# A change to a kernel

A Trainium2 kernel in Tile. Each change is traced through the code before it is run; then its result is given, and at the end why.

## The inputs

From the reference program:

~~~python
D_MODEL = 1024
BATCH = 1
SEQ = 512
DEPTH = 2
CHUNK = 64
Q_BLOCK = 128
HEAD_DIM = 64
D_MIX = D_MODEL
A_HEADS = 6
A_LEFT_CHUNKS = 8
A_REL_MAX = 128
A_NUM_REL = CHUNK + A_REL_MAX
B_HEADS = 5
IDX_HEADS = 8
IDX_DIM = 32
TOPK_MAX = 256
C_HEADS = 5
C_Q_RANK = 384
C_KV_RANK = 256
C_NOPE = 64
C_ROPE = 32
C_V = 64
D_FF = 2816
ROPE_THETA = 10000.0
EPS = 1e-6
NEG = -1e30
A_W = A_HEADS * HEAD_DIM
B_W = B_HEADS * HEAD_DIM
C_W = C_HEADS * C_V
IN_SIZES = (A_W, A_W, A_W, B_W, B_W, B_W, IDX_HEADS * IDX_DIM, IDX_DIM, IDX_HEADS,
            C_Q_RANK, C_KV_RANK, C_ROPE)
D_IN = 3 * A_W + 3 * B_W + IDX_HEADS * IDX_DIM + IDX_DIM + IDX_HEADS + C_Q_RANK + C_KV_RANK + C_ROPE
DEPTH_2 = 1
N_MEM = 256
FOX_HEADS = D_MODEL // HEAD_DIM
FOX_W = FOX_HEADS * HEAD_DIM
SB_HEADS = D_MODEL // HEAD_DIM
SB_W = SB_HEADS * HEAD_DIM
LRU_W = D_MODEL
LRU_BLOCKS = D_MODEL // HEAD_DIM
LRU_BW = LRU_W // LRU_BLOCKS
LRU_CONV = 4
LRU_C = 8.0
MEM_HEADS = 4
MEM_W = MEM_HEADS * MEM_HD
def setup_inputs(seed=0):
    out = dict(first_inputs(seed))
    for name, value in second_inputs(seed + 1).items():
        if name != "x":
            out[name + "_2"] = value
    return out
def setup_inputs(seed=0):
    import zlib
    import numpy as np
    out = dict(_drawn_inputs(seed))
    spreads = {}
    factors = {'ffn1_norm': 3.017,
     'mix_norm': 2.918,
     'a_rel_bias': 4.658,
     'c_q_norm': 8.0,
     'c_kv_norm': 8.0,
     'ffn2_norm': 3.848,
     'attn_norm_g_2': 6.161,
     'mem_norm_g_2': 8.0,
     'fox_q_norm_g_2': 8.0,
     'fox_k_norm_g_2': 8.0,
     'lru_conv_b_2': 4.781,
     'lru_b_a_2': 46.94,
     'lru_b_x_2': 40.879,
     'mem_q_norm_g_2': 8.0,
     'mem_k_norm_g_2': 8.0,
     'b_gate_2': 29.943,
     'ffn_norm_g_2': 14.202,
     'ffn_conv_b_2': 40.447}
    for name, (base, spread) in spreads.items():
        noise = np.random.default_rng([zlib.crc32(name.encode()), seed]).standard_normal(out[name].shape)
        drawn = base * np.exp(spread * noise) if base else spread * noise
        out[name] = __import__('jax').numpy.asarray(drawn.astype(out[name].dtype))
    for name, factor in factors.items():
        out[name] = (out[name] * factor).astype(out[name].dtype)
    return out
~~~

## The kernel

This version passes the check below. Parts that the changes do not touch are left out, as marked.

~~~python
import numpy as np
from contextlib import ExitStack
import concourse.bass as bass
import concourse.tile as tile
from concourse import mybir
import concourse._compat as _compat
def _warn_once_fixed(msg, *args, **kwargs):
    pass
_compat.warn_once_per_call_stack = _warn_once_fixed
_compat.log.warn_once_per_call_stack = _warn_once_fixed
FT = mybir.dt.float32
FR = mybir.dt.float32r
AF = mybir.ActivationFunctionType
OP = mybir.AluOpType
P = 128
S = 512
D = 1024
KD = 8
DFF = 2816
NF = 22
HALVES = ((0, 12), (12, 22))
DEPTH = 2
NEG = -1e30
EPS = 1e-6
A_H, B_H, C_H = 6, 5, 5
OFF = (0, 128, 384, 768)
SLOTS = {"hs": 8, "ys": 8, "qk": 4, "v": 4, "pt": 6}
PRM = {}
NPRM = 0
def _prm(name, n):
    global NPRM
    PRM[name] = NPRM
    NPRM += n
for _l in range(DEPTH):
    _prm(f"ffn1_{_l}", 8)
    _prm(f"mix_{_l}", 8)
    _prm(f"ffn2_{_l}", 8)
    _prm(f"cq_{_l}", 3)
    _prm(f"ckv_{_l}", 2)
_prm("final", 8)
for _n, _c in (("attn2", 8), ("memn", 8), ("ffnn2", 8), ("fqg", 1), ("fkg", 1), ("cw", 32), ("cb", 8), ("ba", 8),
               ("bx", 8), ("lam", 8), ("mqg", 2), ("mkg", 2), ("bg", 32), ("fcw", 66), ("fcb", 22), ("bf", 1)):
    _prm(_n, _c)
def _cols(W, cols):
    K = W.shape[0]
    return W[:, cols].reshape(K // P, P, len(cols)).transpose(1, 0, 2).reshape(P, -1)
def _tiles(W, n=P):
    K, N = W.shape
    return np.ascontiguousarray(
        W.reshape(K // P, P, N // n, n).transpose(2, 1, 0, 3).reshape(N // n, P, K // P * n))
def _down(W):
    out = []
    for a, b in HALVES:
        g = (b - a) // 2
        h = W[a * P:b * P].reshape(2, g, P, 8, P).transpose(3, 0, 2, 1, 4).reshape(16, P, g * P)
        out.append(np.ascontiguousarray(h))
    return out
def _rot_table(dim, rows):
    inv = (np.float32(10000.0) ** (-np.arange(0, dim, 2, dtype=np.float32) / np.float32(dim))).astype(np.float32)
    ang = (np.arange(S, dtype=np.float32)[None, :] * inv[:, None]).astype(np.float32)
    c, s = np.cos(ang).astype(np.float32), np.sin(ang).astype(np.float32)
    c = np.concatenate([c, c], 0)
    s = np.concatenate([-s, s], 0)
    r = rows // dim
    return np.tile(c, (r, 1)), np.tile(s, (r, 1))
def layout(i):
# ... lines 67 to 77 left out
    for n in ("fox_q_norm_g", "fox_k_norm_g"):
        pc.append(np.tile(j[n], 2)[:, None])
# ... lines 80 to 89 left out
    at = {"fq": 0, "fk": 1024, "fv": 2048, "ff": 3072, "lx": 3088, "lg": 4112, "sq": 5136, "sk": 6160, "sv": 7184,
          "mq": 8208}
# ... lines 92 to 112 left out
    for l in range(DEPTH):
# ... lines 114 to 139 left out
        o[f"wo_{l}"] = _tiles(i["w_out"][l])
        rel = np.clip(ar(P)[:, None] + 384 - ar(S)[None, :], -63, 128) + 63
        o[f"rel_{l}"] = np.ascontiguousarray(i["a_rel_bias"][l][:, rel])
    cb, sb = _rot_table(64, P)
# ... lines 144 to 148 left out
    fold[0:32] = np.tile(e, (1, 4))
    fold[32:64] = np.tile(e, (1, 4))
# ... lines 151 to 154 left out
class Build:
    def __init__(self, ctx, tc, I):
        self.tc, self.nc, self.I = tc, tc.nc, I
        nc = self.nc
        e = ctx.enter_context
        self.hlp = e(tc.tile_pool(name="hlp", bufs=1))
        self.wp = e(tc.tile_pool(name="wp", bufs=3))
        self.xp = e(tc.tile_pool(name="xp", bufs=1))
        self.fp = e(tc.tile_pool(name="fp", bufs=7))
        self.sp = e(tc.tile_pool(name="sp", bufs=2))
        self.cp = e(tc.tile_pool(name="cp", bufs=1))
        self.np_ = e(tc.tile_pool(name="np_", bufs=1))
        self.tp = e(tc.tile_pool(name="tp", bufs=12))
        self.pp = e(tc.tile_pool(name="pp", bufs=8, space=bass.MemoryType.PSUM))
        self.dp = e(tc.tile_pool(name="dp", bufs=1, space=bass.MemoryType.DRAM))
        self.prm = self.cp.tile([P, NPRM], FT, name="prm")
        nc.sync.dma_start(self.prm, I["prm"])
        self.cst = self.cp.tile([P, 2 * P], FT, name="cst")
        nc.sync.dma_start(self.cst, I["cst"])
        self.ident = self.cst[:, :P]
        self.ones = self.cp.tile([P, 1], FT, name="ones")
        nc.vector.memset(self.ones, 1.0)
        self.x = []
        self.wc = 0
        self.pend = []
    def hl(self, tag):
        return self.hlp.tile([P, 2, S], FR, name=tag, bufs=SLOTS[tag])
    def f(self):
        return self.fp.tile([P, S], FT, name="f")
    def mx(self):
        return self.xp.tile([P, S], FT, name="x", bufs=8)
    def ps(self):
        return self.pp.tile([P, S], FT, name="ps")
    def tiny(self, n=1):
        t = self.tp.tile([P, 8], FT, name="tiny")
        return t[:, :n]
    def g(self, name, k=0):
        c = PRM[name] + k
        return self.prm[:, c:c + 1]
    def load_x(self):
        for k in range(KD):
            t = self.mx()
            self.nc.sync.dma_start(t, self.I["xT"][k])
            self.x.append(t)
    def weights(self, ap, n):
        nc = self.nc
        raw = self.wp.tile([P, 1024], FT, name="raw", bufs=2)
        h = self.wp.tile([P, 1024], FR, name="wh", bufs=4)
        lo = self.wp.tile([P, 1024], FR, name="wl", bufs=4)
        nc.sync.dma_start(raw[:, :n], ap)
        nc.scalar.activation(h[:, :n], raw[:, :n], AF.Copy)
        self.wc += 1
        e = nc.vector if self.wc % 2 else nc.gpsimd
        e.tensor_sub(lo[:, :n], raw[:, :n], h[:, :n].bitcast(FT))
        return h, lo
    def split(self, dst, src, rows=slice(0, P), cols=slice(0, S), eng=None):
        nc = self.nc
        nc.scalar.activation(dst[rows, 0, cols], src, AF.Copy)
        (eng or nc.vector).tensor_sub(dst[rows, 1, cols], src, dst[rows, 0, cols].bitcast(FT))
    def mm3(self, out, wh, wl, xh, xl, start, stop):
        mm = self.nc.tensor.matmul
        mm(out, wh, xh, start=start, stop=False)
        mm(out, wh, xl, start=False, stop=False)
        mm(out, wl, xh, start=False, stop=stop)
    def proj(self, out, w, hs, off=0, m=P, stride=None, start=True, stop=True):
        wh, wl = w
        stride = stride or m
        n = len(hs)
        for k, h in enumerate(hs):
            c = slice(k * stride + off, k * stride + off + m)
            self.mm3(out, wh[:, c], wl[:, c], h[:, 0, :], h[:, 1, :], start and k == 0, stop and k == n - 1)
    def rstd(self, xs, d):
        nc = self.nc
        acc = None
        for k, x in enumerate(xs):
            q = self.f()
            nc.scalar.activation(q, x, AF.Square)
            if acc is None:
                acc = q
            else:
                nc.gpsimd.tensor_add(acc, acc, q)
        pt = self.ps()
        for t in range(4):
            nc.tensor.matmul(pt[:, t:t + 1], acc[:, t * P:(t + 1) * P], self.ones[:, 0:1], start=True, stop=True)
        m, y = self.tiny(4), self.np_.tile([P, 4], FT, name="rc", bufs=3)
        nc.vector.tensor_scalar(m, pt[:, 0:4], 1.0 / d, EPS, op0=OP.mult, op1=OP.add)
        self.rsqrt(y, m, 4)
        pb = self.ps()
        for t in range(4):
            nc.tensor.transpose(pb[:, t * P:(t + 1) * P], y[:, t:t + 1].to_broadcast([P, P]), self.ident)
        rb = self.np_.tile([P, S], FT, name="rb", bufs=2)
        nc.scalar.activation(rb, pb, AF.Copy)
        return rb, y
    def rsqrt(self, y, m, n):
        nc = self.nc
        e = self.tiny(n)
        nc.vector.memset(e, -0.5)
        nc.gpsimd.tensor_tensor(y, m, e, op=OP.pow)
        t = self.tiny(n)
        for _ in range(1):
            nc.vector.tensor_mul(t, y, y)
            nc.vector.tensor_mul(t, t, m)
            nc.vector.tensor_scalar(t, t, -0.5, 1.5, op0=OP.mult, op1=OP.add)
            nc.vector.tensor_mul(y, y, t)
    def scaled(self, x, g, tag="hs"):
        nc = self.nc
        t = self.hl(tag)
        nc.scalar.activation(t[:, 0, :], x, AF.Copy, scale=g)
        nc.vector.scalar_tensor_tensor(t[:, 1, :], x, g, t[:, 0, :].bitcast(FT), op0=OP.mult, op1=OP.subtract)
        return t
    def norm(self, name, spill=False):
        hs = [self.scaled(self.x[k], self.g(name, k)) for k in range(KD)]
        rb, rc = self.rstd(self.x, D)
        if spill:
            self.xd = self.dp.tile([KD, P, S], FT, name="xd", bufs=2)
            for k in range(KD):
                self.nc.sync.dma_start(self.xd[k], self.x[k])
        return hs, rb, rc
    def add_back(self, n, po):
        t = self.f()
        self.nc.sync.dma_start(t, self.xd[n])
        self.x[n] = self.mx()
        self.nc.vector.tensor_add(self.x[n], t, po)
    def hidden_tag(self, n):
        return "ys" if n < 8 else "qk" if n < 12 else "v" if n < 16 else "pt"
    def ffn(self, f, l):
        nc, I = self.nc, self.I
        hs, rb, _ = self.norm(f"ffn{f}_{l}")
        for half, (a, b) in enumerate(HALVES):
            hid = []
            for n in range(a, b):
# ... lines 286 to 296 left out
                nc.vector.tensor_mul(u, u, ga)
                t = self.hl(self.hidden_tag(n))
                self.split(t, u)
                hid.append(t)
            kg = (b - a) // 2
            wd = I[f"wd{f}{'ab'[half]}_{l}"]
            for n in range(KD):
                po = self.ps()
                for q in range(2):
                    w = self.weights(wd[2 * n + q], kg * P)
                    self.proj(po, w, hid[q * kg:(q + 1) * kg], start=q == 0, stop=q == 1)
                nc.vector.scalar_tensor_tensor(self.x[n], po, 0.5, self.x[n], op0=OP.mult, op1=OP.add)
    def head(self, q, k, rows, bias, v, sub, y, mask=None, tmp=None):
        nc = self.nc
        st = self.sp.tile([P, 1280], FT, name="st")
        for i in range(4):
            n = (i + 1) * P
            c = slice(OFF[i], OFF[i] + n)
            ps = self.ps()
            t = slice(i * P, (i + 1) * P)
            self.mm3(ps[:, :n], q[rows, 0, t], q[rows, 1, t], k[rows, 0, :n], k[rows, 1, :n], True,
                     mask is None)
            if mask is not None:
                nc.tensor.matmul(ps[:, t], self.idb, mask, start=False, stop=True)
            mn, sm = self.tiny(), self.tiny()
            nc.vector.tensor_tensor_reduce(st[:, c], ps[:, :n], bias(i), -1.0, 3e38, OP.add, OP.min, mn)
            nc.scalar.activation(st[:, c], st[:, c], AF.Exp, bias=mn, scale=-1.0, accum_out=sm)
            nc.vector.reciprocal(sm, sm)
            nc.gpsimd.tensor_scalar(st[:, c], st[:, c], sm, 0.0, op0=OP.mult, op1=OP.add)
        self.mix_values(st, v, sub, y, tmp)
    def stick(self, q, k, rows, v, sub, y, tmp):
        nc = self.nc
        st = self.sp.tile([P, 1280], FT, name="st")
        for i in range(4):
            n = (i + 1) * P
            ps = self.ps()
            t = slice(i * P, (i + 1) * P)
            self.mm3(ps[:, :n], q[rows, 0, t], q[rows, 1, t], k[rows, 0, :n], k[rows, 1, :n], True, False)
            nc.tensor.matmul(ps[:, t], self.idb, self.sbm, start=False, stop=True)
            r = self.f()
            o = OFF[i]
            nc.scalar.activation(r[:, :n], ps[:, :n], AF.Sigmoid, scale=-1.0)
            nc.scalar.activation(st[:, o:o + n], ps[:, :n], AF.Sigmoid)
            b = r[:, :n][:, ::-1]
            nc.vector.tensor_tensor_scan(b, b, b, 1.0, op0=OP.mult, op1=OP.min)
            nc.gpsimd.tensor_mul(st[:, o:o + n - 1], st[:, o:o + n - 1], r[:, 1:n])
        self.mix_values(st, v, sub, y, tmp)
    def mix_values(self, st, v, sub, y, tmp):
        nc = self.nc
        po = self.ps()
        for j in range(4):
            pt = self.ps()
            for i in range(j, 4):
                nc.tensor.transpose(pt[:, i * P:(i + 1) * P], st[:, OFF[i] + j * P:OFF[i] + (j + 1) * P], self.ident)
            w = self.hl("pt") if j != 3 else w1
            if j == 1:
                w1 = w
            c = slice(j * P, S)
            self.split(w, pt[:, c], cols=self.packed(j))
            self.pv(po, v, j, sub, w, c, j == 0, j == 3)
        self.fold(po, y, tmp)
    def packed(self, j):
        return slice(0, P) if j == 3 else slice(j * P, S)
    def vview(self, v):
        return v.rearrange("p a b -> p (a b)").rearrange("p (j h x d) -> p j h x d", j=4, h=2, x=2)
    def pv(self, po, v, j, sub, w, c, start, stop):
        va = v.rearrange("p a b -> p (a b)")
        o = j * 256 + sub * P
        b = self.packed(j)
        self.nc.tensor.matmul(po[:, c], va[:, o:o + P], w[:, 0, b], start=start, stop=False)
        self.nc.tensor.matmul(po[:, c], va[:, o:o + P], w[:, 1, b], start=False, stop=stop)
    def fold(self, po, y, tmp):
        t = self.f() if tmp is None else tmp
        self.nc.scalar.activation(t[0:64], po[64:128], AF.Copy)
        self.nc.vector.tensor_add(y, po[0:64], t[0:64])
    def values(self, ps, vs, t, rc, heads, off=0):
        nc = self.nc
        for p, v in enumerate(vs):
            nh = min(2, heads - 2 * p)
            src = ps[:, off + p * P:off + p * P + nh * 64].rearrange("p (h d) -> p h d", d=64)
            vv = self.vview(v)
            nc.scalar.activation(vv[:, t, :nh, 0, :], src, AF.Copy, scale=rc)
            nc.vector.scalar_tensor_tensor(vv[:, t, :nh, 1, :], src, rc, self.vview(v.bitcast(FT))[:, t, :nh, 0, :],
                                           op0=OP.mult, op1=OP.subtract)
    def tokens(self, hs, ws, wn, kg, n, done, nt=4):
        K = len(hs)
        for t in range(nt):
            out = self.ps()
            c = slice(t * P, (t + 1) * P)
            for k in range(K):
                wh, wl = ws[k // kg]
                o = (k % kg) * wn
                self.mm3(out[:, :n], hs[k][:, 0, c], hs[k][:, 1, c], wh[:, o:o + n], wl[:, o:o + n],
                         k == 0, k == K - 1)
            done(t, out)
    def rope(self, ps, rb, scale, tab, r, rows=slice(0, P), tag="qk", src=None):
        nc = self.nc
        f, g = self.f(), self.f()
        src = src or rows
        nc.vector.scalar_tensor_tensor(f[rows], ps[src], scale, rb[src], op0=OP.mult, op1=OP.mult)
        n = rows.stop
        for a in range(0, n, 2 * r):
# ... lines 399 to 405 left out
        return t
    def plain(self, ps, rb, scale):
        nc = self.nc
        f = self.f()
        nc.vector.scalar_tensor_tensor(f, ps, scale, rb, op0=OP.mult, op1=OP.mult)
        t = self.hl("qk")
        self.split(t, f, eng=nc.gpsimd)
        return t
    def table(self, k):
        t = self.mx()
        self.nc.sync.dma_start(t, self.I["tabs"][k])
        return t
    def out_tile(self, y):
        t = self.hl("ys")
        self.split(t, y, eng=self.nc.gpsimd)
        return t
    def mix(self, l):
        nc, I = self.nc, self.I
        hs, rb, rc = self.norm(f"mix_{l}", spill=True)
# ... lines 425 to 428 left out
        win = I[f"win_{l}"]
        def tile_of(n):
            w = self.weights(win[n], D)
            ps = self.ps()
            self.proj(ps, w, hs)
            return ps
        yslots = {}
        def yout(head):
            t, s = divmod(head, 2)
            if t // 2 not in yslots:
                yslots[t // 2] = self.hlp.tile([P, 2, S], FT, name="ys", bufs=SLOTS["ys"])
            return yslots[t // 2][64 * s:64 * s + 64, t % 2, :]
        qi = [self.rope(tile_of(n), rb, 1.0, (ci, si), 16, tag="pt") for n in range(2)]
        ps = tile_of(2)
        f = self.f()
        nc.vector.tensor_mul(f, ps, rb)
# ... lines 445 to 447 left out
        nc.tensor.matmul(pr[:96], self.cst[64:128, P:P + 96], f[64:128], start=True, stop=True)
        ki, kr = self.hl("pt"), self.mx()
        self.split(ki, pk)
        nc.scalar.activation(kr[64:96], pr[64:96], AF.Copy)
        wh, wl = self.weights(I[f"wiw_{l}"], 64)
        pw = self.ps()
        for t in range(4):
            c = slice(t * P, (t + 1) * P)
            for k in range(KD):
                self.mm3(pw[:, 8 * t:8 * t + 8], hs[k][:, 0, c], hs[k][:, 1, c], wh[:, 8 * k:8 * k + 8],
                         wl[:, 8 * k:8 * k + 8], k == 0, k == KD - 1)
        iw = self.np_.tile([P, 4, 16], FT, name="iw")[:, :, :8]
        for t in range(4):
            nc.vector.tensor_scalar(iw[:, t, :], pw[:, 8 * t:8 * t + 8], rc[:, t:t + 1], 0.0625, op0=OP.mult, op1=OP.mult)
        sel = [None] + [self.mx() for _ in range(3)]
        for i in range(1, 4):
            n = (i + 1) * P
            t = slice(i * P, (i + 1) * P)
            sc = sel[i][:, :n]
            for h in range(8):
                r = slice(32 * (h % 4), 32 * (h % 4) + 32)
                q = qi[h // 4]
                ps = self.ps()
                self.mm3(ps[:, :n], q[r, 0, t], q[r, 1, t], ki[r, 0, :n], ki[r, 1, :n], True, True)
                e = self.f()
                nc.scalar.activation(e[:, :n], ps[:, :n], AF.Relu)
                if h:
                    nc.vector.scalar_tensor_tensor(sc, e[:, :n], iw[:, i, h:h + 1], sc, op0=OP.mult, op1=OP.add)
                else:
                    nc.vector.tensor_scalar(sc, e[:, :n], iw[:, i, h:h + 1], None, op0=OP.mult)
            nc.vector.memset(sc[0:64, n - 64:n], NEG)
        lat = []
        for n in range(5):
            ps = tile_of(3 + n)
            f = self.f()
            nc.vector.tensor_mul(f, ps, rb)
            lat.append(f)
        cq = [self.scaled(lat[n], self.g(f"cq_{l}", n), "ys") for n in range(3)]
        ckv = [self.scaled(lat[3 + n], self.g(f"ckv_{l}", n), "ys") for n in range(2)]
        rq, _ = self.rstd(lat[:3], 384)
        rk, rkc = self.rstd(lat[3:], 256)
        mq = self.mx()
        nc.vector.tensor_scalar(mq[0:64], rq[0:64], 96.0 ** -0.5, None, op0=OP.mult)
        nc.vector.scalar_tensor_tensor(mq[64:128], rq[64:128], 96.0 ** -0.5, tk[64:128], op0=OP.mult, op1=OP.mult)
        wkn = self.weights(I[f"wukv_{l}"][0], 640)
        wv = self.weights(I[f"wukv_{l}"][1], 640)
        cv = [self.hl("v") for _ in range(3)]
        self.tokens(ckv, [wv], 320, 2, 320, lambda t, p: self.values(p, cv, t, rkc[:, t:t + 1], C_H))
        for p in range(3):
            m = P if p < 2 else 64
            pkn = self.ps()
            self.proj(pkn[:m], wkn, ckv, off=p * P, m=m, stride=320)
            for s in range(2 if p < 2 else 1):
                h = 2 * p + s
                k = self.hl("qk")
                f = self.f()
                a = slice(64 * s, 64 * s + 64)
                nc.vector.tensor_mul(f[0:64], pkn[a], rk[a])
                nc.sync.dma_start(f[64:96], kr[64:96])
                self.split(k, f[0:96], rows=slice(0, 96), eng=nc.gpsimd)
                w = self.weights(I[f"wuq_{l}"][h], 384)
                pq = self.ps()
                self.proj(pq, w, cq)
                f, g = self.f(), self.f()
                nc.vector.tensor_mul(f, pq, mq)
                nc.scalar.activation(g[64:96], f[96:128], AF.Copy)
                nc.vector.tensor_add(f[64:96], f[64:96], g[64:96])
                q = self.hl("qk")
                self.split(q, f[0:96], rows=slice(0, 96), eng=nc.gpsimd)
                self.head(q, k, slice(0, 96), lambda i: dmask[:, S - (i + 1) * P:], cv[p], s, yout(11 + h))
        wa = [self.weights(I[f"wav_{l}"][g], 768) for g in range(4)]
        av = [self.hl("ys") for _ in range(3)]
        self.tokens(hs, wa, 384, 2, 384, lambda t, p: self.values(p, av, t, rc[:, t:t + 1], A_H))
        for p in range(3):
            q = self.plain(tile_of(8 + 2 * p), rb, 0.125)
            k = self.plain(tile_of(9 + 2 * p), rb, 1.0)
            for s in range(2):
                bt = self.f()
                nc.sync.dma_start(bt, I[f"rel_{l}"][2 * p + s])
                nc.gpsimd.memset(bt[0:64, 448:512], NEG)
                self.head(q, k, slice(64 * s, 64 * s + 64), lambda i: bt[:, S - (i + 1) * P:], av[p], s, yout(2 * p + s))
        cb, sb = self.table(0), self.table(1)
        wb = [self.weights(I[f"wbv_{l}"][g], 640) for g in range(4)]
        bv = [self.hl("v") for _ in range(3)]
        self.tokens(hs, wb, 320, 2, 320, lambda t, p: self.values(p, bv, t, rc[:, t:t + 1], B_H))
        for i in range(1, 4):
            sc = sel[i][:, :(i + 1) * P]
            for _ in range(16):
                m8 = self.tiny(8)
                nc.vector.max(m8, sc)
                nc.vector.match_replace(sc, m8, sc, -3e38)
            nc.vector.tensor_scalar(sc, sc, -2e38, NEG, op0=OP.is_gt, op1=OP.mult)
        for p in range(3):
            r = slice(0, P if p < 2 else 64)
            psq = tile_of(14 + 2 * p)
            q = self.rope(psq, rb, 0.125, (cb, sb), 32, r)
            if p < 2:
                k = self.rope(tile_of(15 + 2 * p), rb, 1.0, (cb, sb), 32, r)
            else:
                k = self.rope(psq, rb, 1.0, (cb, sb), 32, r, src=slice(64, 128))
            for s in range(2 if p < 2 else 1):
                self.head(q, k, slice(64 * s, 64 * s + 64),
                          lambda i: sel[i][:, :(i + 1) * P] if i else dmask[:, 384:],
                          bv[p], s, yout(6 + 2 * p + s))
        ys = [self.hl("hs") for _ in range(KD)]
        order = (0, 1, 2, 6, 7, 3, 4, 5)
        for k in order:
            self.split(ys[k], yslots[k // 2][:, k % 2, :])
        po = {}
        w = {}
        def part(n, ks):
            if n not in po:
                w[n] = self.weights(I[f"wo_{l}"][n], D)
                po[n] = self.ps()
            for k in ks:
                c = slice(k * P, (k + 1) * P)
                self.mm3(po[n], w[n][0][:, c], w[n][1][:, c], ys[k][:, 0, :], ys[k][:, 1, :], k == 0, k == 5)
        for n in range(3):
            part(n, order[:-1])
# ... lines 567 to 572 left out
    def final(self):
        nc = self.nc
        rb, _ = self.rstd(self.x, D)
        for k in range(KD):
            nc.vector.scalar_tensor_tensor(self.x[k], self.x[k], self.g("final", k), rb, op0=OP.mult, op1=OP.mult)
    def consts2(self):
        nc = self.nc
        BF = mybir.dt.bfloat16
        c = self.cp
        self.bones = c.tile([P, 2], FT, name="bones")
# ... lines 583 to 585 left out
        self.idb = c.tile([P, P], BF, name="idb")
# ... lines 587 to 591 left out
        self.sbm = c.tile([P, P], BF, name="sbm")
# ... lines 593 to 596 left out
        self.fxm = c.tile([P, P], BF, name="fxm")
        nc.vector.tensor_copy(self.fxm, t[:, P:2 * P])
        self.lru_c = c.tile([P, 8], FT, name="lru_c")
        lam = self.prm[:, PRM["lam"]:PRM["lam"] + 8]
        e = self.tiny(8)
        nc.scalar.activation(e, lam, AF.Abs)
        nc.scalar.activation(e, e, AF.Exp, scale=-1.0)
        nc.scalar.activation(e, e, AF.Ln, bias=self.ones[:, 0:1])
        m = self.tiny(8)
        nc.vector.tensor_scalar(m, lam, -1.0, 0.0, op0=OP.mult, op1=OP.max)
        nc.vector.tensor_add(m, m, e)
        nc.vector.tensor_scalar(self.lru_c, m, -8.0, None, op0=OP.mult)
        self.gq8 = c.tile([P, 3], FT, name="gq8")
        nc.vector.tensor_scalar(self.gq8[:, 0:1], self.g("fqg"), 0.125, None, op0=OP.mult)
        nc.vector.tensor_scalar(self.gq8[:, 1:3], self.prm[:, PRM["mqg"]:PRM["mqg"] + 2], -0.0625, None, op0=OP.mult)
        self.mixed = [self.mx() for k in range(KD)]
    def col_rms(self, fs, sel, d, n):
        nc = self.nc
        nt = fs[0].shape[-1] // P
        pt = self.ps()
        acc = None
        for f in fs:
            q = self.f()[:, :nt * P]
            nc.scalar.activation(q, f, AF.Square)
            if acc is None:
                acc = q
            else:
                nc.gpsimd.tensor_add(acc, acc, q)
        for t in range(nt):
            nc.tensor.matmul(pt[:, n * t:n * t + n], acc[:, t * P:(t + 1) * P], sel, start=True, stop=True)
        m, y = self.tiny(nt * n), self.np_.tile([P, 8], FT, name="cr", bufs=4)[:, :nt * n]
        nc.vector.tensor_scalar(m, pt[:, :nt * n], 1.0 / d, EPS, op0=OP.mult, op1=OP.add)
        self.rsqrt(y, m, nt * n)
        return y
    def col_bcast(self, y, n, nt=4):
        nc = self.nc
        pb = self.ps()
        if n > 1:
            w = self.f()
            nc.vector.tensor_copy(w.rearrange("p (a d) -> p a d", d=P // n)[:, :nt * n],
                                  y.unsqueeze(2).to_broadcast([P, nt * n, P // n]))
        for t in range(nt):
            src = w[:, t * P:(t + 1) * P] if n > 1 else y[:, t:t + 1].to_broadcast([P, P])
            nc.tensor.transpose(pb[:, t * P:(t + 1) * P], src, self.ident)
        return pb
    def qknorm(self, ps, rb, gain):
        nc = self.nc
        f = self.f()
        nc.vector.tensor_mul(f, ps, rb)
        y = self.col_rms([f], self.bones, 64, 2)
        pb = self.col_bcast(y, 2)
        nc.vector.scalar_tensor_tensor(f, pb, gain, f, op0=OP.mult, op1=OP.mult)
        t = self.hl("qk")
        self.split(t, f, eng=nc.gpsimd)
        return t
    def vgroup(self, hs, name, grp, rc):
        w = [self.weights(self.I[name][2 * grp + q], 1024) for q in range(2)]
        vs = [self.hl("v") for _ in range(2)]
        self.tokens(hs, w, 256, 4, 256, lambda t, p: self.values(p, vs, t, rc[:, t:t + 1], 4))
        return vs
    def branch(self, n, ys, hs, rb):
        nc, I = self.nc, self.I
        for d in range(KD):
# ... lines 660 to 675 left out
    def conv(self, out, x, taps, b):
        nc = self.nc
        n = len(taps)
        nc.vector.tensor_scalar(out, x, taps[n - 1], b, op0=OP.mult, op1=OP.add)
        for d in range(1, n):
            nc.vector.scalar_tensor_tensor(out[:, d:], x[:, :S - d], taps[n - 1 - d], out[:, d:],
                                           op0=OP.mult, op1=OP.add)
    def ring(self, name, i):
        return self.rings[name][i % len(self.rings[name])]
    def fox(self, hs, rb, rc):
        nc, I = self.nc, self.I
# ... lines 687 to 703 left out
        dc = self.dp.tile([16, S], FT, name="dc")
        nc.sync.dma_start(dc, cum)
        fq = self.np_.tile([P, 4, 16], FT, name="iw")
        nc.scalar.activation(fq.rearrange("p a b -> p (a b)"), pq[:, :64], AF.Copy)
        ys = []
# ... lines 709 to 722 left out
                def bias(i):
                    t = self.ring("bt", i)
                    n = (i + 1) * P
                    nc.gpsimd.tensor_scalar(t[:, :n], fb[:, :n], -1.0, fq[:, i, h:h + 1], op0=OP.mult, op1=OP.add)
                    return t[:, :n]
# ... lines 728 to 731 left out
    def lru(self, hs, rb, rc):
        nc, I = self.nc, self.I
        wa = self.weights(I["w2la_"], D)
        wx = self.weights(I["w2lx_"], D)
        ys = []
        for d in range(KD):
# ... lines 738 to 771 left out
            nc.gpsimd.tensor_mul(v, v, u)
            nc.scalar.activation(v, v, AF.Tanh, scale=float(np.sqrt(2 / np.pi)))
            nc.vector.scalar_tensor_tensor(u, v, 1.0, u, op0=OP.add, op1=OP.mult)
            nc.vector.scalar_tensor_tensor(u, u, 0.5, xc, op0=OP.mult, op1=OP.mult)
            ys.append(self.out_tile(u))
        self.branch(1, ys, hs, rb)
    def sb(self, hs, rb, rc):
        nc, I = self.nc, self.I
        ys = []
        for p in range(8):
            if p % 2 == 0:
                vs = self.vgroup(hs, "w2sv", p // 2, rc)
            qk = []
            for nm, scale in (("w2sq", 0.125), ("w2sk", 1.0)):
                w = self.weights(I[nm][p], D)
                ps = self.ps()
                self.proj(ps, w, hs)
                qk.append(self.plain(ps, rb, scale))
            y = self.ring("y", p)
            for s in range(2):
                self.stick(qk[0], qk[1], slice(64 * s, 64 * s + 64), vs[p % 2], s, y[64 * s:64 * s + 64],
                           self.ring("fold", s))
            ys.append(self.out_tile(y))
        self.branch(2, ys, hs, rb)
    def memkv(self):
        nc, I = self.nc, self.I
        M = 256
        xs = []
        for k in range(0, KD, 2):
            t = self.f()
            nc.sync.dma_start(t.rearrange("p (a b) -> p a b", a=2), I["memT"][k:k + 2].rearrange("a p b -> p a b"))
            xs += [t[:, :M], t[:, M:]]
        hs = []
        for k in range(KD):
            if k % 2 == 0:
                t = self.hl("qk")
            o = slice((k % 2) * M, (k % 2) * M + M)
            g = self.g("memn", k)
            nc.scalar.activation(t[:, 0, o], xs[k], AF.Copy, scale=g)
            nc.vector.scalar_tensor_tensor(t[:, 1, o], xs[k], g, t[:, 0, o].bitcast(FT), op0=OP.mult, op1=OP.subtract)
            hs.append(t[:, :, o])
        y = self.col_rms(xs, self.ones[:, 0:1], D, 1)
        pb = self.col_bcast(y, 1, 2)
        rb = self.f()
        nc.scalar.activation(rb[:, :M], pb[:, :M], AF.Copy)
        mk = []
        for h in range(4):
            fs = []
            for d in range(2):
                w = self.weights(I["w2mk"][2 * h + d], D)
                ps = self.ps()
                self.proj(ps[:, :M], w, hs)
                f = self.f()[:, :M]
                nc.vector.tensor_mul(f, ps[:, :M], rb[:, :M])
                fs.append(f)
            yk = self.col_rms(fs, self.ones[:, 0:1], 256, 1)
            pb = self.col_bcast(yk, 1, 2)
            t = self.hl("v")
            for d in range(2):
                nc.vector.scalar_tensor_tensor(fs[d], pb[:, :M], self.g("mkg", d), fs[d], op0=OP.mult, op1=OP.mult)
                self.split(t, fs[d], cols=slice(d * M, d * M + M))
            mk.append(t)
        mv = []
        for c in range(2):
            ws = [self.weights(I["w2mv"][4 * c + g], 1024) for g in range(4)]
            ps = [self.ps() for _ in range(2)]
            for k in range(KD):
                wh, wl = ws[k // 2]
                o = slice((k % 2) * 512, (k % 2) * 512 + 512)
                for t in range(2):
                    a = slice(t * P, (t + 1) * P)
                    self.mm3(ps[t], hs[k][:, 0, a], hs[k][:, 1, a], wh[:, o], wl[:, o], k == 0, k == KD - 1)
            row = []
            for t in range(2):
                v = self.hl("pt")
                nc.scalar.activation(v[:, 0, :], ps[t], AF.Copy, scale=y[:, t:t + 1])
                nc.vector.scalar_tensor_tensor(v[:, 1, :], ps[t], y[:, t:t + 1], v[:, 0, :].bitcast(FT),
                                               op0=OP.mult, op1=OP.subtract)
                row.append(v)
            mv.append(row)
        self.mk, self.mv = mk, mv
    def mem(self, hs, rb, rc):
        nc, I = self.nc, self.I
        M = 256
        ys = []
        for h in range(4):
            fs = []
            for d in range(2):
                w = self.weights(I["w2mq"][2 * h + d], D)
# ... lines 861 to 863 left out
                nc.vector.tensor_mul(f, ps, rb)
                fs.append(f)
            yq = self.col_rms(fs, self.ones[:, 0:1], 256, 1)
            pb = self.col_bcast(yq, 1)
            qs = []
            for d in range(2):
                nc.vector.scalar_tensor_tensor(fs[d], pb, self.gq8[:, 1 + d:2 + d], fs[d], op0=OP.mult, op1=OP.mult)
                t = self.hl("qk")
                self.split(t, fs[d], eng=nc.gpsimd)
                qs.append(t)
            st = self.sp.tile([P, 1280], FT, name="st")
            for i in range(4):
                ps = self.ps()
                t = slice(i * P, (i + 1) * P)
                for d in range(2):
                    o = slice(d * M, d * M + M)
                    k = self.mk[h]
                    self.mm3(ps[:, :M], qs[d][:, 0, t], qs[d][:, 1, t], k[:, 0, o], k[:, 1, o], d == 0, d == 1)
                mn, sm = self.tiny(), self.tiny()
                nc.vector.tensor_reduce(mn, ps[:, :M], axis=mybir.AxisListType.X, op=OP.min)
                c = slice(i * M, i * M + M)
                nc.scalar.activation(st[:, c], ps[:, :M], AF.Exp, bias=mn, scale=-1.0, accum_out=sm)
                nc.vector.reciprocal(sm, sm)
                nc.gpsimd.tensor_scalar(st[:, c], st[:, c], sm, 0.0, op0=OP.mult, op1=OP.add)
            W = []
            for t in range(2):
                pt = self.ps()
                for i in range(4):
                    nc.tensor.transpose(pt[:, i * P:(i + 1) * P], st[:, i * M + t * P:i * M + (t + 1) * P], self.ident)
                w = self.hl("pt")
                self.split(w, pt)
                W.append(w)
            for d in range(2):
                po = self.ps()
                o = (h % 2) * M + d * P
                for t in range(2):
                    v = self.mv[h // 2][t]
                    self.mm3(po, v[:, 0, o:o + P], v[:, 1, o:o + P], W[t][:, 0, :], W[t][:, 1, :], t == 0, t == 1)
                y = self.hl("ys")
                self.split(y, po)
                ys.append(y)
        self.branch(3, ys, hs, rb)
    def block2(self, which="mem,fox,lru,sb", norm=False):
        nc = self.nc
# ... lines 908 to 910 left out
        self.md = self.dp.tile([KD, P, S], FT, name="md")
        if norm:
            self.final()
        hs, rb, rc = self.norm("attn2", spill=True)
        if "mem" in which:
            self.memkv()
        self.rings = {n: [self.mx() for _ in range(2)] for n in ("bt", "fb", "y", "fold")}
        for n in which:
            getattr(self, n)(hs, rb, rc)
        ms = []
        for k in range(KD):
            m = self.f()
            nc.sync.dma_start(m, self.md[k])
            t = self.hl("ys")
            self.split(t, m)
            ms.append(t)
# ... lines 927 to 932 left out
        nc, I = self.nc, self.I
        hs, rb, _ = self.norm("ffnn2")
# ... lines 935 to 961 left out
FULL = (("ffn", 1, 0), ("mix", 0), ("ffn", 2, 0), ("ffn", 1, 1), ("mix", 1), ("ffn", 2, 1), ("block2", "mem,fox,lru,sb", True),
        ("ffn2",))
def body(ctx, tc, I, O, stages=FULL):
    b = Build(ctx, tc, I)
    b.load_x()
    for st in stages:
        getattr(b, st[0])(*st[1:])
    for k in range(KD):
        tc.nc.sync.dma_start(O["out"][k], b.x[k])
def kernel(**inputs):
# ... lines 972 to 974 left out
    arrays, I = {}, {}
    for name, a in layout(inputs).items():
        arrays[f"in_{name}_dram"] = a
        I[name] = nc.dram_tensor(f"in_{name}_dram", a.shape, FT, kind="ExternalInput").ap()
    O = {"out": nc.dram_tensor("out_0_dram", (KD, P, S), FT, kind="ExternalOutput").ap()}
# ... lines 980 to 985 left out
~~~

## The check

Each version is built for the chip and then run in the instruction-level simulator with its race detector on. The run must end, and the outputs must be finite and agree with the reference within bounds. A version can fail by a data race, a semaphore race, a deadlock, NaN or inf, wrong values, a read of memory that it has not written, or a refusal by the build. The simulator fills memory that was never written with NaN and refuses most reads of bytes that still belong to an earlier tile. Tile gives a tile its slot at its first write; tiles of one tag take their slots in the order in which the code first writes them, while other ready work may be reordered; a deadlock over slots is found when the kernel is built.

## Change 1, to the kernel above

~~~diff
--- before.py
+++ after.py
@@ -24,6 +24,9 @@
 EPS = 1e-6
 A_H, B_H, C_H = 6, 5, 5
 OFF = (0, 128, 384, 768)
+BANKS = {"pd": 3, "pa": 4, "po": 1}
+TBUFS = {"tiny": 4, "ta": 6, "t8": 2}
+FBUFS = {"f": 5, "fa": 2}
 SLOTS = {"hs": 8, "ys": 8, "qk": 4, "v": 4, "pt": 6}
 PRM = {}
 NPRM = 0
@@ -164,8 +167,8 @@
         self.sp = e(tc.tile_pool(name="sp", bufs=2))
         self.cp = e(tc.tile_pool(name="cp", bufs=1))
         self.np_ = e(tc.tile_pool(name="np_", bufs=1))
-        self.tp = e(tc.tile_pool(name="tp", bufs=12))
-        self.pp = e(tc.tile_pool(name="pp", bufs=8, space=bass.MemoryType.PSUM))
+        self.tp = e(tc.tile_pool(name="tp", bufs=6))
+        self.pp = e(tc.tile_pool(name="pp", bufs=1, space=bass.MemoryType.PSUM))
         self.dp = e(tc.tile_pool(name="dp", bufs=1, space=bass.MemoryType.DRAM))
         self.prm = self.cp.tile([P, NPRM], FT, name="prm")
         nc.sync.dma_start(self.prm, I["prm"])
@@ -179,14 +182,14 @@
         self.pend = []
     def hl(self, tag):
         return self.hlp.tile([P, 2, S], FR, name=tag, bufs=SLOTS[tag])
-    def f(self):
-        return self.fp.tile([P, S], FT, name="f")
+    def f(self, tag="f"):
+        return self.fp.tile([P, S], FT, name=tag, bufs=FBUFS[tag])
     def mx(self):
         return self.xp.tile([P, S], FT, name="x", bufs=8)
-    def ps(self):
-        return self.pp.tile([P, S], FT, name="ps")
-    def tiny(self, n=1):
-        t = self.tp.tile([P, 8], FT, name="tiny")
+    def ps(self, tag="pd"):
+        return self.pp.tile([P, S], FT, name=tag, bufs=BANKS[tag])
+    def tiny(self, n=1, tag="tiny"):
+        t = self.tp.tile([P, 8], FT, name=tag, bufs=TBUFS[tag])
         return t[:, :n]
     def g(self, name, k=0):
         c = PRM[name] + k
@@ -312,13 +315,13 @@
         for i in range(4):
             n = (i + 1) * P
             c = slice(OFF[i], OFF[i] + n)
-            ps = self.ps()
+            ps = self.ps("pa")
             t = slice(i * P, (i + 1) * P)
             self.mm3(ps[:, :n], q[rows, 0, t], q[rows, 1, t], k[rows, 0, :n], k[rows, 1, :n], True,
                      mask is None)
             if mask is not None:
                 nc.tensor.matmul(ps[:, t], self.idb, mask, start=False, stop=True)
-            mn, sm = self.tiny(), self.tiny()
+            mn, sm = self.tiny(1, "ta"), self.tiny(1, "ta")
             nc.vector.tensor_tensor_reduce(st[:, c], ps[:, :n], bias(i), -1.0, 3e38, OP.add, OP.min, mn)
             nc.scalar.activation(st[:, c], st[:, c], AF.Exp, bias=mn, scale=-1.0, accum_out=sm)
             nc.vector.reciprocal(sm, sm)
@@ -329,7 +332,7 @@
         st = self.sp.tile([P, 1280], FT, name="st")
         for i in range(4):
             n = (i + 1) * P
-            ps = self.ps()
+            ps = self.ps("pa")
             t = slice(i * P, (i + 1) * P)
             self.mm3(ps[:, :n], q[rows, 0, t], q[rows, 1, t], k[rows, 0, :n], k[rows, 1, :n], True, False)
             nc.tensor.matmul(ps[:, t], self.idb, self.sbm, start=False, stop=True)
@@ -343,9 +346,9 @@
         self.mix_values(st, v, sub, y, tmp)
     def mix_values(self, st, v, sub, y, tmp):
         nc = self.nc
-        po = self.ps()
+        po = self.ps("po")
         for j in range(4):
-            pt = self.ps()
+            pt = self.ps("pa")
             for i in range(j, 4):
                 nc.tensor.transpose(pt[:, i * P:(i + 1) * P], st[:, OFF[i] + j * P:OFF[i] + (j + 1) * P], self.ident)
             w = self.hl("pt") if j != 3 else w1
@@ -366,7 +369,7 @@
         self.nc.tensor.matmul(po[:, c], va[:, o:o + P], w[:, 0, b], start=start, stop=False)
         self.nc.tensor.matmul(po[:, c], va[:, o:o + P], w[:, 1, b], start=False, stop=stop)
     def fold(self, po, y, tmp):
-        t = self.f() if tmp is None else tmp
+        t = self.f("fa") if tmp is None else tmp
         self.nc.scalar.activation(t[0:64], po[64:128], AF.Copy)
         self.nc.vector.tensor_add(y, po[0:64], t[0:64])
     def values(self, ps, vs, t, rc, heads, off=0):
@@ -467,9 +470,9 @@
             for h in range(8):
                 r = slice(32 * (h % 4), 32 * (h % 4) + 32)
                 q = qi[h // 4]
-                ps = self.ps()
+                ps = self.ps("pa")
                 self.mm3(ps[:, :n], q[r, 0, t], q[r, 1, t], ki[r, 0, :n], ki[r, 1, :n], True, True)
-                e = self.f()
+                e = self.f("fa")
                 nc.scalar.activation(e[:, :n], ps[:, :n], AF.Relu)
                 if h:
                     nc.vector.scalar_tensor_tensor(sc, e[:, :n], iw[:, i, h:h + 1], sc, op0=OP.mult, op1=OP.add)
@@ -522,7 +525,7 @@
             q = self.plain(tile_of(8 + 2 * p), rb, 0.125)
             k = self.plain(tile_of(9 + 2 * p), rb, 1.0)
             for s in range(2):
-                bt = self.f()
+                bt = self.f("fa")
                 nc.sync.dma_start(bt, I[f"rel_{l}"][2 * p + s])
                 nc.gpsimd.memset(bt[0:64, 448:512], NEG)
                 self.head(q, k, slice(64 * s, 64 * s + 64), lambda i: bt[:, S - (i + 1) * P:], av[p], s, yout(2 * p + s))
@@ -533,7 +536,7 @@
         for i in range(1, 4):
             sc = sel[i][:, :(i + 1) * P]
             for _ in range(16):
-                m8 = self.tiny(8)
+                m8 = self.tiny(8, "t8")
                 nc.vector.max(m8, sc)
                 nc.vector.match_replace(sc, m8, sc, -3e38)
             nc.vector.tensor_scalar(sc, sc, -2e38, NEG, op0=OP.is_gt, op1=OP.mult)
@@ -873,13 +876,13 @@
                 qs.append(t)
             st = self.sp.tile([P, 1280], FT, name="st")
             for i in range(4):
-                ps = self.ps()
+                ps = self.ps("pa")
                 t = slice(i * P, (i + 1) * P)
                 for d in range(2):
                     o = slice(d * M, d * M + M)
                     k = self.mk[h]
                     self.mm3(ps[:, :M], qs[d][:, 0, t], qs[d][:, 1, t], k[:, 0, o], k[:, 1, o], d == 0, d == 1)
-                mn, sm = self.tiny(), self.tiny()
+                mn, sm = self.tiny(1, "ta"), self.tiny(1, "ta")
                 nc.vector.tensor_reduce(mn, ps[:, :M], axis=mybir.AxisListType.X, op=OP.min)
                 c = slice(i * M, i * M + M)
                 nc.scalar.activation(st[:, c], ps[:, :M], AF.Exp, bias=mn, scale=-1.0, accum_out=sm)
@@ -887,14 +890,14 @@
                 nc.gpsimd.tensor_scalar(st[:, c], st[:, c], sm, 0.0, op0=OP.mult, op1=OP.add)
             W = []
             for t in range(2):
-                pt = self.ps()
+                pt = self.ps("pa")
                 for i in range(4):
                     nc.tensor.transpose(pt[:, i * P:(i + 1) * P], st[:, i * M + t * P:i * M + (t + 1) * P], self.ident)
                 w = self.hl("pt")
                 self.split(w, pt)
                 W.append(w)
             for d in range(2):
-                po = self.ps()
+                po = self.ps("po")
                 o = (h % 2) * M + d * P
                 for t in range(2):
                     v = self.mv[h // 2][t]
~~~

### Trace

1. The diff in order.
 - New tables: `BANKS` (pd 3, pa 4, po 1), `TBUFS` (tiny 4, ta 6, t8 2), `FBUFS` (f 5, fa 2).
 - Pool defaults: `tp` 12 to 6, `pp` 8 to 1, both overridden by per-tag `bufs`.
 - `f`, `ps`, `tiny` take a tag. The default tags are "f", "pd", "tiny".
 - `head`: scores in "pa", `mn`/`sm` in "ta".
 - `stick`: scores in "pa".
 - `mix_values`: `po` in "po", transposes in "pa".
 - `fold`: scratch in "fa".
 - Indexer in `mix`: `ps` in "pa", `e` in "fa".
 - Relative bias `bt` in "fa"; `m8` in "t8".
 - `mem`: scores and transposes in "pa", `mn`/`sm` in "ta", output in "po".
 No shape, index or arithmetic changes.

2. Space. PSUM: a [128, 512] fp32 tile is 2048 bytes per partition, one bank. 3 + 4 + 1 = 8 banks, and the Trainium skill's page on PSUM gives 8 banks per partition, so it fits exactly. SBUF: "f" 5 + "fa" 2 = 7 slots of 2048 bytes, the former 7. Tiny: 4 + 6 + 2 = 12, the former 12. No growth. `hl` already separates slots by `name=tag, bufs=SLOTS[tag]`, so names act as tags here and the split takes effect. Every tag passed in the diff is a key of its table.

3. "po", one bank. Does a second `po` need the bank before the first can leave? In `mix_values` the writes are `pv` for j = 0 to 3, then `fold` reads `po[64:128]` and `po[0:64]`. The next head's `po` is first written in its own j = 0 `pv`. The previous fold depends on nothing from that head, so the bank is freed. In `mem`, d = 0 fills `po`, `split(y, po)` reads it twice, then d = 1 writes. One live tile at a time.

4. "pa", four banks. Head i = 0..3 writes four score tiles; each is read by the reduce into `st` and is then free. In `mix_values` each `pt` is read by `split` and freed. For j = 3, `w1` is reused in columns 0:128 after j = 1's `pv`, as before. The indexer's `ps` is read by the Relu only. The peak that is forced live is one, against four.

5. "ta" and "t8". Per row: `mn`, `sm` are written, used by Exp, reciprocal and the gpsimd scaling, then dead. Two are forced live out of 6. `m8` is written by `max` and read by `match_replace`, one of 2. "tiny", 4: `rstd` holds `m`, then `e` and `t` in `rsqrt`, three live (`y` is in `np_`). Fits. `consts2` in its printed lines holds `e` and `m`: two.

6. "fa", two slots. Indexer: `e` is read by one vector op; at most one needed. In the A heads, `bt` occupies a slot through four rows and `fold`'s `t` takes the second. First writes run bt(s=0), fold t, bt(s=1), fold t. bt(s=1) waits only for bt(s=0)'s readers or the fold read, neither of which needs bt(s=1). This closes.

7. "pd", three banks. `rstd` uses `pt` then `pb`. `qknorm` frees its input after the multiply, then uses `pt` and `pb`. `memkv` holds two `ps` for the value rows. `part(n, order[:-1])` for n = 0, 1, 2 holds exactly three accumulators. The lines that finish them (567 to 572) are left out; so are the bodies of `lru`, `fox` and `branch` in part. Nothing printed needs a fourth.

8. "f", now five slots: which printed places hold many? Start with the first stage, `ffn`. `rstd(self.x, D)` keeps `acc` and one `q`, because `acc = q` for k = 0 and later `q` tiles die at `tensor_add`. Two forced live. The hidden loop's `u` and `ga` are few in the printed part; the remaining lines are left out.

9. Next, `mix`, the latent block:
 `for n in range(5): ps = tile_of(3 + n); f = self.f(); nc.vector.tensor_mul(f, ps, rb); lat.append(f)`.
 Trip n = 0 writes lat[0], n = 2 writes lat[2], n = 4 writes lat[4]. All take tag "f". Can any leave before the fifth is written? lat[0..2] are read by `scaled` for `cq` and again by `rstd(lat[:3], 384)`; lat[3..4] by `scaled` for `ckv` and again by `rstd(lat[3:], 256)`. Both `rstd` calls come after the loop, so all five stay live: 5 of 5 slots.

10. Now `rstd(lat[:3], 384)`, trip k = 0: `q = self.f()` and `nc.scalar.activation(q, x, AF.Square)` with x = lat[0]. `q` is a sixth "f" tile. Its first write needs a free slot.
 - lat[0] is released only after all its accessors, and this very Square is its last reader.
 - lat[1] and lat[2] are last read by the Squares of k = 1 and k = 2, whose outputs are later "f" tiles and cannot be first-written ahead of this `q`.
 - lat[3] and lat[4] are last read by the Squares of the second `rstd`, later still.
 So the Square waits for a slot that only it or its successors can free.

11. Could the two "fa" slots rescue it? `rstd` calls `self.f()` with the default tag, and tags do not share slots. Could reordering help? Running the second `rstd`'s Squares first would also require a new "f" tile, and first writes of a tag keep code order. Older "f" tiles (the `f` of `tile_of(2)`, the rope temporaries) may already be gone, which only gets back to the five counted. No schedule exists.

12. Against the old version: seven slots of "f" held lat[0..4] = 5, `acc` = 6, second `q` = 7. That is exactly the earlier pool size, so it could proceed: k = 1's `q` takes slot 7, is added into `acc`, and is freed. Moving two slots to "fa" took away precisely `acc` and `q`.

13. A second place: `memkv` loads four "f" tiles (two 256-wide views each), all read again by `col_rms(xs, ...)`. There `acc` is the fifth; the Square of `xs[1]` needs a sixth while t0 is still read by that Square and t1 to t3 by later ones. Five slots fail here too, though later in the program.

14. Weighing. The PSUM split, the tiny split and "fa" close on their counts in the printed lines. The "f" tag is over-subscribed in `mix` 0, reached in the second stage: six tiles must coexist in five slots, on every schedule. No data is wrongly read, since Tile withholds the slot instead of overwriting. The forecast is a slot deadlock found while the kernel is being built, first at the Square of lat[0].

Verdict before the run: it deadlocks (chance of passing: 2 in 100).

### Result

The version deadlocked.

~~~text
DeadlockException: Deadlock detected!
Tile wh_3591 (needed by I-3594, InstActivation from kernel.py::208) is waiting for a slot of tag 'wh' (without tag= or offset=, a tile's tag is its name) of pool 'wp' (bufs=4); all of that tag's slots are held by wh_3286, wh_3292, wh_3366, wh_3475.
Tile f_3223 (needed by I-3224, InstActivation from kernel.py::234) is waiting for a slot of tag 'f' (without tag= or offset=, a tile's tag is its name) of pool 'fp' (bufs=5); all of that tag's slots are held by f_3074, f_3107, f_3140, f_3173, f_3206.
Tile raw_3813 (needed by I-3816, InstDMACopy from kernel.py::207) is waiting for a slot of tag 'raw' (without tag= or offset=, a tile's tag is its name) of pool 'wp' (bufs=2); all of that tag's slots are held by raw_3590, raw_3698.
If the tiles on a line above must be live at the same time, raise bufs= for their tag or give some of them another tag.
  line 983, in kernel: with tile.TileContext(nc) as tc:
~~~

## Trying a fix

Steps 9 to 12 found this: f_3074 to f_3206 are the five `lat` tiles filling `bufs=5`, and f_3223 is the first Square's `q`. The `wh` and `raw` lines follow from that stall. Step 13 names the same slip in `col_rms`. Both square scratches need slots outside "f".

~~~diff
--- before.py
+++ after.py
@@ -231,5 +231,5 @@
         acc = None
         for k, x in enumerate(xs):
-            q = self.f()
+            q = self.f("fa")
             nc.scalar.activation(q, x, AF.Square)
             if acc is None:
@@ -620,5 +620,5 @@
         acc = None
         for f in fs:
-            q = self.f()[:, :nt * P]
+            q = self.f("fa")[:, :nt * P]
             nc.scalar.activation(q, f, AF.Square)
             if acc is None:
~~~

The latents then need five "f" slots of five and `memkv` four for its inputs. `acc` and one further `q` fill both "fa" slots, and no `bt` has to stay live across either routine. SBUF does not grow, which matters because the printed pools already come close to 208 KiB. The risk is the left-out code of `lru`, `fox` and `ffn2`, which may need a sixth "f" tile or a fourth "pd" bank; passing is still more likely. Chance of passing: 72 in 100.

The patched version passed the check.

The pass bears out the cause; the version was not run on a chip. The patch cures the fault within the same slots. It gives up part of the separation, since norm squares now share "fa" with `e`, `bt` and `fold`. "Both square scratches need slots outside "f"" is too strong: by the printed counts six "f" slots and one "fa" slot suffice as well, in the same seven slots; no run tried that. No run tested the `col_rms` hunk alone. No further printed place needs mending.

## Why change 1 failed

The deciding rule, from the check's statement, is that a tile takes its slot at its first write and that first writes of one tag keep code order; it holds the slot until the last of its accessors. A Square that is the last reader of its input therefore needs a free slot for its output before it can give one back. Before the change the single "f" tag had seven slots against the six needed, so one was to spare.

On a chip. The build stops while the instructions are being ordered, so no program exists and nothing reaches a chip.

The trace in hindsight. The forecast was right, and by the right cause; steps 9 to 11 decided it.

Step 12 is false: "`acc` = 6, second `q` = 7. That is exactly the earlier pool size". `lat[0]` is released by its Square, so the second `q` joins four latents and `acc`: six. "took away precisely `acc` and `q`" is false too: the new tag is one slot short.

Step 5 is false: "three live". `t` is first written by a multiply that needs `y`, after the pow has read `e`, so two are forced.

Step 13's second fault, in `memkv`, counts correctly at six in five, but no run showed it alone; the patched version mends it as well. Steps 7 and 8 left unseen lines open. The failing run does not settle them, but the patched version keeps `BANKS`, `FBUFS` and those lines unchanged and passes, so they fit in the new slots.

To carry over. When a shared tag is split into smaller ones, recount for each tag the tiles that a list keeps alive until a later pass, plus the outputs that pass must write before it frees the first of them.
